# A change to a kernel

A Trainium2 kernel in Tile. Each change is traced through the code before it is run; then its result is given, and at the end why.

## The inputs

From the reference program:

~~~python
D_MODEL = 2048
BATCH = 1
SEQ = 256
DEPTH = 1
DEC_BATCH = 8
DEC_SEQ = 4
PAST_LEN = 2048
PAGE_SIZE = 128
MIX_WIDTH = D_MODEL
HEAD_DIM = 128
A_WIDTH = MIX_WIDTH // 2
A_HEADS = A_WIDTH // HEAD_DIM
DILATED_CONFIGS = ((128, 1), (512, 4), (2048, 16))
A_BUF = max(w for w, _ in DILATED_CONFIGS)
B_WIDTH = MIX_WIDTH - A_WIDTH
B_HEADS = 4
B_DV = B_WIDTH // B_HEADS
B_DK = B_DV // 2
GATE_RANK = 16
GATE_TAU = 16.0
GLA_CHUNK = 64
D_FF = 4 * D_MODEL
RMS_EPS = 1e-6
N_IN = 3 * A_WIDTH + 2 * B_HEADS * B_DK + 2 * B_WIDTH + GATE_RANK
kernel_name = "hymba_dilated_gla_decoder_step"
_drawn_inputs = setup_inputs
def setup_inputs(seed: int = 0) -> dict:
    key = jax.random.key(seed)
    ks = jax.random.split(key, 16)
    lb = min(A_BUF, PAST_LEN)
    nrm = jax.random.normal
    f32 = jnp.float32
    return {
        "x_prompt": nrm(ks[0], (BATCH, SEQ, D_MODEL), f32),
        "x_sample": nrm(ks[1], (DEC_BATCH, DEC_SEQ, D_MODEL), f32),
        "cache_win_k": nrm(ks[2], (DEPTH, DEC_BATCH, lb, A_HEADS, HEAD_DIM), f32),
        "cache_win_v": nrm(ks[3], (DEPTH, DEC_BATCH, lb, A_HEADS, HEAD_DIM), f32),
        "state_gla": nrm(ks[4], (DEPTH, DEC_BATCH, B_HEADS, B_DK, B_DV), f32),
        "attn_norm_g": 1.0 + 0.02 * nrm(ks[5], (DEPTH, D_MODEL), f32),
        "w_in": nrm(ks[6], (DEPTH, D_MODEL, N_IN), f32) * D_MODEL ** -0.5,
        "q_norm_g": 1.0 + 0.02 * nrm(ks[7], (DEPTH, HEAD_DIM), f32),
        "k_norm_g": 1.0 + 0.02 * nrm(ks[8], (DEPTH, HEAD_DIM), f32),
        "w_gate2": nrm(ks[9], (DEPTH, GATE_RANK, B_HEADS * B_DK), f32) * GATE_RANK ** -0.5,
        "b_gate": 0.1 * nrm(ks[10], (DEPTH, B_HEADS * B_DK), f32),
        "gla_norm_g": 1.0 + 0.02 * nrm(ks[11], (DEPTH, B_HEADS, B_DV), f32),
        "w_out": nrm(ks[12], (DEPTH, MIX_WIDTH, D_MODEL), f32) * MIX_WIDTH ** -0.5,
        "mlp_norm_g": 1.0 + 0.02 * nrm(ks[13], (DEPTH, D_MODEL), f32),
        "w_up": nrm(ks[14], (DEPTH, D_MODEL, D_FF), f32) * D_MODEL ** -0.5,
        "w_down": nrm(ks[15], (DEPTH, D_FF, D_MODEL), f32) * D_FF ** -0.5,
    }
def setup_inputs(seed=0):
    import zlib
    import numpy as np
    out = dict(_drawn_inputs(seed))
    spreads = {}
    factors = {'q_norm_g': 8.0, 'k_norm_g': 2.695, 'gla_norm_g': 6.646, 'mlp_norm_g': 3.189}
    for name, (base, spread) in spreads.items():
        noise = np.random.default_rng([zlib.crc32(name.encode()), seed]).standard_normal(out[name].shape)
        drawn = base * np.exp(spread * noise) if base else spread * noise
        out[name] = __import__('jax').numpy.asarray(drawn.astype(out[name].dtype))
    for name, factor in factors.items():
        out[name] = (out[name] * factor).astype(out[name].dtype)
    return out
~~~

## The kernel

This version passes the check below. Parts that the changes do not touch are left out, as marked.

~~~python
from collections import deque
from contextlib import ExitStack
import numpy as np
import concourse.bass as bass
import concourse.tile as tile
from concourse import mybir
from concourse._compat import with_exitstack
from concourse.masks import make_identity
import concourse._compat as _compat
def _warn_once_fixed(msg, *args, **kwargs):
    kwargs.pop("level", None)
_compat.warn_once_per_call_stack = _warn_once_fixed
_compat.log.warn_once_per_call_stack = _warn_once_fixed
try:
    import concourse.bass as _b
    _b.log.warn_once_per_call_stack = _warn_once_fixed
except Exception:
    pass
F32 = mybir.dt.float32
F32R = mybir.dt.float32r
BF = mybir.dt.bfloat16
U8 = mybir.dt.uint8
AF = mybir.ActivationFunctionType
OP = mybir.AluOpType
AX = mybir.AxisListType.X
PSUM = bass.MemoryType.PSUM
D = 2048
NP = 256
NS = 32
NT = NP + NS
DFF = 8192
KT = D // 128
SC = 128 ** -0.5
EPS = 1e-6
NKEY = 7 * 128 + 32
def _mult(d):
    d = np.asarray(d)
    return ((d >= 0) * ((d <= 128).astype(int) + ((d % 4 == 0) & (d <= 512)) + ((d % 16 == 0) & (d <= 2048))))
def _constants():
    i = np.arange(128)
    same = (i[:, None] // 64) == (i[None, :] // 64)
    upto = ((i[:, None] <= i[None, :]) & same) / 16.0
    after = ((i[:, None] > i[None, :]) & same) / 16.0
# ... lines 44 to 72 left out
class Clock:
    ENG = {"PE": "PE", "DVE": "DVE", "Activation": "ACT", "Pool": "POOL", "SP": "SP"}
    def __init__(self):
        self.t = {"PE": 0.0, "DVE": 0.0, "ACT": 0.0, "POOL": 0.0, "SP": 0.0, "bus": 0.0}
        self.wr, self.rd, self.order, self.free = {}, {}, {}, {}
        self.mode = None
        self.on = True
    @staticmethod
    def region(ap):
        dims = [tuple(d) for d in ap.ap]
        size = 2 if ap.dtype == BF else 1 if ap.dtype == U8 else 4
        row = 1
        for n in list(ap.tensor.shape)[1:]:
            row *= n
        p0, f0 = divmod(ap.offset, max(row, 1))
        f1 = f0 + 1 + sum((n - 1) * st for st, n in dims[1:] if st > 0)
        if str(ap.tensor._space).endswith(bass.MemoryType.PSUM):
            return p0, p0 + dims[0][1], 0, 1 << 20
        return p0, p0 + dims[0][1], f0 * size, f1 * size
    @staticmethod
    def tile_of(x):
        ap = getattr(x, "bass_ap", None)
        return ap if ap is not None and hasattr(ap.tensor, "tag") else None
    @staticmethod
    def over(log, r, eng):
        return max((t for q, t, e in log if e != eng and q[0] < r[1] and r[0] < q[1] and q[2] < r[3] and r[2] < q[3]),
                   default=0.0)
    def slot(self, tensor):
        n = tensor.name
        if n not in self.free:
            line = self.order.setdefault(str(tensor.cap_key), [])
            bufs = tensor.bufs or tensor.tag_meta.bufs
            old = line[-bufs] if len(line) >= bufs else None
            self.free[n] = self.last(old) if old else 0.0
            line.append(n)
        return self.free[n]
    def last(self, n):
        return max((t for log in (self.wr, self.rd) for _, t, _ in log.get(n, ())), default=0.0)
    def room(self, key, bufs, n=1):
        line = self.order.get(key, [])
        return max((self.last(line[-bufs + i]) for i in range(n) if len(line) >= bufs - i > 0), default=0.0)
    def ready(self, ap):
        return self.over(self.wr.get(ap.tensor.name, ()), self.region(ap), None)
    def cost(self, i, eng, ins, outs):
        op = str(i.opcode)
        n = 1
        for ap in (*ins, *outs):
            k = 1
            for st, c in list(ap.ap)[1:]:
                k *= c
            n = max(n, k)
        ps = any(str(ap.tensor._space).endswith(bass.MemoryType.PSUM) for ap in (*ins, *outs))
        small = sum(1 for ap in ins[1:] if all(c == 1 for _, c in list(ap.ap)[1:]))
        if eng == "ACT":
            return (67 if ps else 95) + 0.833 * n + (100 if small else 0) + (110 if len(outs) > 1 else 0)
        if eng == "DVE":
            if "Reciprocal" in op:
                return 60 + 6.3 * n
            if len(ins) - small == 1 and len(outs) == 1 and not ps and "Reduce" not in op:
                return 75 + 0.53 * n
            return 75 + 1.04 * n + (55 if small else 0)
# ... lines 134 to 136 left out
    def matmul(self, i, ins, outs):
        x, w = ins[0], ins[1]
        n = 1
        for st, c in list(x.ap)[1:]:
            n *= c
        m = 1
        for st, c in list(w.ap)[1:]:
            m *= c
        k = list(w.ap)[0][1]
        if x.dtype == F32R:
            c, tiled = max(13 + n / 2.4, m + 5), None
        elif x.dtype == BF:
            c, tiled = n / 2.4 + 3, None
        elif getattr(i, "is_transpose", False) or "ranspose" in str(getattr(i, "perf_mode", "")):
            c, tiled = max(n / 2.4 + 3, 0.85 * m), None
        else:
            tiled = (32 if m <= 32 else 64 if m <= 64 else 128, 32 if k <= 32 else 64 if k <= 64 else 128)
            c = max(4 * n / 2.4 + 4, 1.7 * m) * tiled[0] / 128 * tiled[1] / 128
            tiled = None if tiled == (128, 128) else tiled
        if tiled != self.mode:
            c, self.mode = c + 100, tiled
        return c
    def note(self, i):
# ... lines 160 to 168 left out
        for a, r in regions[0]:
            start = max(start, self.over(self.wr.get(a.tensor.name, ()), r, eng))
        for a, r in regions[1]:
            n = a.tensor.name
            start = max(start, self.slot(a.tensor), self.over(self.wr.get(n, ()), r, eng),
                        self.over(self.rd.get(n, ()), r, eng))
        if "DMA" in str(i.opcode):
# ... lines 176 to 178 left out
            self.t[eng], eng = start + 100, None
            self.t["bus"] = max(self.t["bus"], start + 500) + size * 4 / 290
            end = self.t["bus"] + 1800
        else:
            self.t[eng] = start + (self.matmul(i, ins, outs) if eng == "PE" else self.cost(i, eng, ins, outs))
            end = self.t[eng] + (200 if eng == "PE" else 130)
        for log, rs in ((self.rd, regions[0]), (self.wr, regions[1])):
            for a, r in rs:
                was = log.setdefault(a.tensor.name, [])
                was[:] = [x for x in was if not (r[0] <= x[0][0] and x[0][1] <= r[1] and r[2] <= x[0][2]
                                                 and x[0][3] <= r[3])][-40:]
                was.append((r, end, eng))
@with_exitstack
def layer(ctx, tc, clk, x_prompt, x_sample, cache_k, cache_v, state, g1, w_in, qg, kg, w_gate2, b_gate,
# ... lines 193 to 205 left out
    cst = ctx.enter_context(tc.tile_pool(name="cst", bufs=1))
    drp = ctx.enter_context(tc.tile_pool(name="drp", bufs=1, space=bass.MemoryType.DRAM))
    qdr = drp.tile([2, 32, 512], F32, name="qdr")
    wp = ctx.enter_context(tc.tile_pool(name="wp", bufs=3))
# ... lines 210 to 212 left out
    def act_copy(out, in_, scale=None):
        if scale is None:
            nc.scalar.activation(out, in_, AF.Copy)
        else:
            nc.scalar.activation(out, in_, AF.Identity, scale=scale)
    def evac(out, in_, scale=None):
        if clk.t["ACT"] <= clk.t["DVE"] + 200:
            act_copy(out, in_, scale)
        elif scale is None:
            nc.vector.tensor_copy(out, in_)
        else:
            nc.vector.tensor_scalar(out, in_, scale, None, op0=OP.mult)
# ... lines 225 to 230 left out
    SPLIT = [0]
    def pair_units(w, c0, kgs):
        u = []
        for g in kgs:
            u.append(len(units))
            units.append((w[:, 4 * g:4 * g + 4, c0:c0 + 256], 1024))
        return u
    def split_half():
        n, i = divmod(nxt["split"], 2)
        w = units[n][1]
        if i == 0:
            wtile[n] += [wpool[0].tile([128, w if w == 1024 else 512], F32R, name=x, tag=x, bufs=wpool[2])
                         for x in ("wh", "wl")]
        st, wh, wl = wtile[n]
        if w == 1024:
            st, wh, wl = (z[:, 512 * i:512 * i + 512] for z in (st, wh, wl))
        else:
            z = wh.rearrange("p (k c) -> p k c", c=32)[:, 8 * i:8 * i + 8]
            st = st[:, 128 * i:128 * i + 128].rearrange("p (k c) -> p k c", c=16)
            wh, wl = z[:, :, 0:16], z[:, :, 16:32]
        act_copy(wh, st)
        nc.vector.tensor_tensor(wl, st, wh.bitcast(F32), op=OP.subtract)
        if i:
            wtile[n] = wtile[n][1:]
        nxt["split"] += 1
    def split_some():
        n, i = divmod(nxt["split"], 2)
        if i or not SPLIT[0] or units[n][1] != 1024:
            split_half()
            return
        st, wh, wl = *wtile[n], *(wpool[0].tile([128, 1024], F32R, name=x, tag=x, bufs=wpool[2]) for x in ("wh", "wl"))
        act_copy(wh, st)
        nc.vector.tensor_tensor(wl, st, wh.bitcast(F32), op=OP.subtract)
        wtile[n] = [wh, wl]
        nxt["split"] += 2
    def split_to(u):
        while nxt["split"] < 2 * u + 2:
            split_half()
    wpool = [wp, 3, 3]
    def advance(u, c=1):
        while True:
            if nxt["split"] < min(2 * len(units), 2 * (u + SPLIT[0]) + c + 1) and nxt["split"] < 2 * nxt["load"]:
                split_some()
            elif nxt["load"] < len(units) and nxt["load"] < nxt["split"] // 2 + wpool[1]:
                feed()
            else:
                break
    def feed():
        n = nxt["load"]
        src, w = units[n]
        st = wpool[0].tile([128, 1024], F32, name="st", tag="st", bufs=wpool[1])
        nc.sync.dma_start(st[:, :w].rearrange("p (k c) -> p k c", k=src.shape[1]), src)
        wtile[n] = [st]
        nxt["load"] += 1
    gens = deque()
    slot = [0]
    MOST = [5]
    def spawn(g, wait=1):
        gens.append([g, wait])
    def pump(most=None):
        slot[0] += 1
        n = 0
        for _ in range(len(gens)):
            g = gens.popleft()
            if g[1] > 0:
                g[1] -= 1
            elif n < (most or MOST[0]):
                try:
                    r = next(g[0])
                except StopIteration:
                    continue
                if r is not None:
                    n += 1
                    g[1] = r
            gens.append(g)
        while late and clk.t["DVE"] < clk.t["PE"] + ROOM + slack[0]:
            late.popleft()()
        return n
    late = deque()
    done = {}
    def wait_for(*keys):
        while not all(k in done for k in keys):
            yield None
    def need(*aps, sd=0):
        while not rush and max([clk.ready(a) for a in aps] + [clk.room(sdk[0], 3, sd)]) > clk.t["PE"] + slack[0]:
            yield None
    def calm(eng="DVE", *aps):
        while not rush and (clk.t[eng] > clk.t["PE"] + ROOM + slack[0]
                            or max([clk.ready(a) for a in aps], default=0) > max(clk.t[eng], clk.t["PE"]) + 100 + slack[0]):
            yield None
    ROOM = 1500
    slack, sdk = [0.0], [None]
    def until(ok):
        n = 0
        while not ok():
            if not pump(9):
                slack[0] += 200
            n += 1
            assert n < 10000, [g[0].__name__ for g in gens]
        slack[0] = 0.0
    def force(key):
        until(lambda: key in done)
    rush = []
    def store(dst, src):
        def g():
            yield 0
            nc.sync.dma_start(dst, src)
            stores[0] -= 1
            yield 0
        stores[0] += 1
        spawn(g(), 1)
    stores = [0]
    def drain():
        rush.append(True)
        while gens:
            g = gens.popleft()
            g[1] = 0
            try:
                next(g[0])
            except StopIteration:
                continue
            gens.append(g)
    mmp = []
    def gemm_pair(us, kgs, x, done, before=None, after=None, nk=4):
        ps = [None, None]
        for i, (u, g) in enumerate(zip(us, kgs)):
            split_to(u)
            advance(u)
            if before:
                before(i)
            xh, xl = x[g]
            wh, wl = wtile[u]
            wh = wh.rearrange("p (k c) -> p k c", k=nk)
            wl = wl.rearrange("p (k c) -> p k c", k=nk)
            for c in range(2):
                if i == 0:
                    ps[c] = mmp[0].tile([128, 512], F32, name="mm", tag="mm")
                o = ps[c][:, :NT]
                for k in range(nk):
                    a = slice(c * 128, c * 128 + 128)
                    mm(o, wh[:, k, a], xh[:, k], start=(i == 0 and k == 0), stop=False)
                    mm(o, wh[:, k, a], xl[:, k], start=False, stop=False)
                    mm(o, wl[:, k, a], xh[:, k], start=False, stop=(i == len(us) - 1 and k == nk - 1))
                if i == len(us) - 1:
                    done(c, ps[c])
                if c and after:
                    after(i)
                pump()
            del wtile[u]
        mmp.reverse()
    cf = cst.tile([128, 424], F32, name="cf")
    upto, after = cf[:, 0:128], cf[:, 128:256]
    uptos, afters, ind = cf[:, 256:288], cf[:, 288:416], cf[:, 416:424]
    ident = cst.tile([128, 128], F32, name="ident")
    make_identity(nc, ident)
    cnt = cst.tile([128, 384 + NKEY], BF, name="cnt")
    cp, cs = cnt[:, 0:384], cnt[:, 384:]
    cmk = cst.tile([128, 288], U8, name="cmk")
    vecs = cst.tile([128, 41], F32, name="vecs")
    g1T, g2T, glaT = vecs[:, 0:16], vecs[:, 16:32], vecs[:, 32:40]
    qgT = vecs[:, 40:41]
    kgB = cst.tile([128, 128], F32, name="kgB")
    w2b = cst.tile([128, 512], F32, name="w2b")
    gaT = cst.tile([128, 384], F32, name="gaT")
    qss = cst.tile([128, 8, 2], F32, name="qss")
    qrs = cst.tile([128, 8, 2], F32, name="qrs")
    qsss = cst.tile([32, 8], F32, name="qsss")
    qgB = cst.tile([32, 128], F32, name="qgB")
    xsp = [None]
    def load_xs(t):
        xsp[0] = t
        for g in range(4):
            nc.sync.dma_start(t[32 * g:32 * g + 32], xs[:, 512 * g:512 * g + 512])
    kss = cst.tile([128, 8, 3], F32, name="kss")
    def rstd_(pool, out, ssq, inv, tag, eps=None):
        shp = list(ssq.shape)
        m = pool.tile(shp, F32, name=tag + "m", tag=f"r_{tag}m", bufs=1)
        y = pool.tile(shp, F32, name=tag + "y", tag=f"r_{tag}y", bufs=1)
        t = pool.tile(shp, F32, name=tag + "t", tag=f"r_{tag}t", bufs=1)
# ... lines 410 to 420 left out
    def rstd(*args):
        for _ in rstd_(*args):
            pass
# ... lines 424 to 437 left out
    FC = 8
# ... lines 439 to 446 left out
    act = ctx.enter_context(tc.tile_pool(name="act", bufs=1))
    pm = ctx.enter_context(tc.tile_pool(name="pm", bufs=3, space=PSUM))
    ph1 = ExitStack()
    phg = ExitStack()
    mixp = ph1.enter_context(tc.tile_pool(name="mixp", bufs=1, side="right"))
    kvp = ph1.enter_context(tc.tile_pool(name="kvp", bufs=6, side="right"))
    sp = ph1.enter_context(tc.tile_pool(name="sp", bufs=1, side="right"))
    pp = ph1.enter_context(tc.tile_pool(name="pp", bufs=2, side="right"))
    gp = phg.enter_context(tc.tile_pool(name="gp", bufs=2, side="right"))
    pt = ph1.enter_context(tc.tile_pool(name="pt", bufs=3, space=PSUM))
    po = ph1.enter_context(tc.tile_pool(name="po", bufs=1, space=PSUM))
    mmp.append(pm)
    def side(name="sd"):
        t = pt.tile([128, 512], F32, name=name, tag="sd")
        sdk[0] = str(t.tensor.cap_key)
        return t
    blk = ((0, 128), (128, 256), (256, 288))
    warm = pp.tile([128, 512], BF, name="warm", tag="raw", bufs=3)
    nc.vector.memset(warm, 0.0)
    xn = []
    for i in range(4):
        t = kvp.tile([128, 2, 512], F32, name="xn", tag="kv")
        nc.sync.dma_start(t, xp[:, 512 * i:512 * i + 512].rearrange("(a p) c -> p a c", a=2))
        if i == 0:
            vr = sp.tile([16, 128], F32, name="vr", tag="on")
            nc.sync.dma_start(vr, g1[0].rearrange("(k p) -> k p", p=128))
            load_xs(sp.tile([128, 1024], F32, name="xsp", tag="sb")[:, :512])
# ... lines 474 to 476 left out
    for i in range(4):
        if i % 2 == 0:
            n0 = kvp.tile([128, 2, 512], F32, name="xn0", tag="kv").rearrange("p a b -> p (a b)")
            nc.sync.dma_start(n0[:32], xs[:, 512 * i:512 * i + 1024])
        xn[i] += (n0[:32, i % 2 * 512:i % 2 * 512 + 512],)
    vr2 = pp.tile([128, NT], F32, name="vr2", tag="raw", bufs=3)[:, :128]
# ... lines 483 to 487 left out
    nc.gpsimd.dma_start(cf, c_f)
    nc.gpsimd.memset(w2b, 0.0)
    for i in (0, 16):
        nc.gpsimd.dma_start(w2b[i:i + 16], w_gate2[0])
    nc.gpsimd.dma_start(w2b[32:33], b_gate)
    for src, c, w in ((c_p, cp, 384), (c_s, cs, NKEY)):
        t = sp.tile([128, 1024], F32, name="ct", tag="sb")
# ... lines 495 to 498 left out
    def halves(i):
        return [act.tile([128, 4, NT], F32R, name=n, tag=f"{n}{i}") for n in ("hi", "lo")]
    hx = [halves(i) for i in range(4)]
    ssx = sp.tile([128, 3, 4], F32, name="ssx")
    vx = sp.tile([128, 3], F32, name="vx")
    rsx = sp.tile([128, 3], F32, name="rsx")
    rB1 = sp.tile([128, NT], F32, name="rB1")
# ... lines 506 to 511 left out
    nc.vector.memset(ssx, 0.0)
    nc.vector.memset(gaT, 1.0)
    nc.vector.memset(kss, 1.0)
    def turn(ps, kt, parts):
        g, r = divmod(kt, 4)
        nc.tensor.transpose(ps[:, 256 - 32 * g:384 - 32 * g], xsp[0][:, 128 * r:128 * r + 128], ident)
        for a in range(2):
            nc.tensor.transpose(ps[:, 128 * a:128 * a + 128], parts[a], ident)
    def turn_x(kt):
        ps = side()
        turn(ps, kt, [t[:, kt % 4 * 128:kt % 4 * 128 + 128] for t in xn[kt // 4][:2]])
        hi, lo = (z[:, kt % 4] for z in hx[kt // 4])
        act_copy(hi, ps[:, :NT], scale=g1T[:, kt:kt + 1])
        nc.vector.scalar_tensor_tensor(lo, ps[:, :NT], g1T[:, kt:kt + 1], hi.bitcast(F32),
                                       op0=OP.mult, op1=OP.subtract)
    mixa = mixb = None
    def gen_rms():
        nonlocal mixa, mixb
        for i in range(4):
            for a, t in enumerate(xn[i]):
                n = t.shape[0]
                jk = mixp.tile([128, 8 * NT], F32, name="jk", tag="mixb" if a == 1 else "mixa")[:n, :512]
# ... lines 534 to 540 left out
        mixa = mixp.tile([128, 8, NT], F32, name="mixa", tag="mixa")
        mixb = mixp.tile([128, 8, NT], F32, name="mixb", tag="mixb")
        nc.vector.tensor_reduce(vx, ssx, axis=AX, op=OP.add)
        yield from rstd_(sp, rsx, vx, 1.0 / D, "x")
        nc.vector.tensor_scalar(vx, vx, EPS / D, EPS * EPS, op0=OP.mult, op1=OP.add)
        yield from need(rsx, vr2, sd=2)
        ps = side()
        nc.tensor.transpose(ps[:, :25], vr2[:25], ident[:25, :25])
        nc.vector.tensor_copy(vecs[:, 16:41], ps[:, :25])
        ps = side()
        for a, (lo, hi) in enumerate(blk):
            n = hi - lo
            nc.tensor.transpose(ps[:, lo:hi], rsx[:n, a:a + 1].to_broadcast([n, 128]), ident[:n, :n])
        nc.vector.tensor_copy(rB1, ps[:, :NT])
        done["rB1"] = True
        kv_load(RING - 1)
        yield 0
    qsam = sp.tile([128, 8, 32], F32, name="qsam")
    ksam = sp.tile([128, 8, 32], F32, name="ksam")
    vnew = sp.tile([128, 2, 128], F32, name="vnew")
    vst = sp.tile([128, 4, 256], F32R, name="vst")
    kst = sp.tile([128, 4, 128], F32R, name="kst")
    Qz = [sp.tile([128, 160], F32, name=f"Qz{i}") for i in range(2)]
    PzA = sp.tile([128, 4 * 128 + 32], F32, name="PzA")
    PzB = sp.tile([128, 3 * 128 + 32], F32, name="PzB")
    for z in (*Qz, PzA, PzB):
        nc.gpsimd.memset(z, 0.0)
    PT = sp.tile([128, 7, 128], F32, name="PT")
    PTn = sp.tile([128, 32], F32, name="PTn")
    sden = sp.tile([128, 8], F32, name="sden")
    scr = sp.tile([128, 6, 32], F32, name="scr")
    kv_items = [(src, half, b, i) for half in range(2) for src in (kc, vc) for b in range(8) for i in range(4)]
    kv_items[80:80] = [(None, 0, b, 0) for b in range(8)]
    kv_tile = {}
    kv_n, kv_used = [0], [0]
    RING = 6
    def kv_load(upto_):
        while kv_n[0] < len(kv_items) and kv_n[0] <= upto_:
            src, half, b, i = kv_items[kv_n[0]]
            t = kvp.tile([128, 2, 512], F32, name="kvt", tag="kv")
            if src is None:
                t = kv_tile[kv_n[0]] = t.rearrange("p a b -> p (a b)").rearrange("p (h v) -> p h v", h=4)
                nc.sync.dma_start(t, state[0, b].rearrange("h k v -> k h v"))
                kv_n[0] += 1
                continue
            c = slice(half * 512, half * 512 + 512)
            if i < 2:
                nc.sync.dma_start(t, src[b, 1536:2048, c].rearrange("(s p) c -> p s c", s=4)[:, 2 * i:2 * i + 2])
            else:
                v = src[b, 0:1536, c].rearrange("(u i r) c -> u i r c", u=3, r=16)
                for u in range(2 if i == 2 else 1):
                    nc.sync.dma_start(t[:, u], v[2 * (i - 2) + u, :, 0:4])
            kv_tile[kv_n[0]] = t
            kv_n[0] += 1
    KV0, KVR, SLACK = 18, 1.5, 2.5
    due = [KV0]
    def pace(n):
        while slot[0] < due[0] and not rush:
            yield None
        due[0] = max(due[0], slot[0] - SLACK) + n * KVR
    def gen_kv():
        it = 0
        for half in range(2):
            h0 = 4 * half
            yield from wait_for(("qs", half))
            nc.sync.dma_start(qdr[half], qn[half])
            S = [po.tile([128, 512], F32, name="S", tag="so")]
            qr, kTd = {}, {}
            def qz(b):
                nc.vector.tensor_copy(Qz[b % 2][:, :128].rearrange("p (j c) -> p j c", j=4)[:, :, 28:32],
                                      qsam[:, h0:h0 + 4, 4 * b:4 * b + 4])
            def rep(b):
                qr[b] = sp.tile([128, 4, 128], F32, name="qr", tag="qr", bufs=2)
                nc.sync.dma_start(qr[b].rearrange("p j c -> p (j c)"),
                                  qdr[half, 4 * b:4 * b + 4][None].to_broadcast([32, 4, 512]))
                qz(b)
            def scores(t, k, b):
                for j in range(4):
                    c = t[:, 128 * j:128 * j + 128]
                    nc.vector.scalar_tensor_tensor(c, c, 1.0, qr[b][:, j], op0=OP.mult, op1=OP.mult,
                                                   accum_out=scr[:, k, 8 * j + b:8 * j + b + 1])
            def dense(b):
                kT = kTd.pop(b)
                for j in range(4):
                    w = 32 * j + 28 - 4 * b
                    mm(S[0][32 * j:32 * j + 32, 384:512], Qz[b % 2][:, w:w + 32], kT[:, j],
                       start=(b == 0), stop=(b == 7), skip_group_check=True)
            rep(0)
            yield 0
            for b in range(8):
                if half == 1 and b == 4:
                    while late and not rush:
                        yield None
                    yield from gen_gs(it)
                    it += 8
                    qz(b)
                for i in range(4):
                    yield from pace(1)
                    while late and not rush:
                        yield None
                    if i == 3:
                        yield from need(kTd[b], Qz[b % 2])
                    elif i == 1:
                        yield from need(kv_tile[it][:, 1], sd=1)
                    kv_load(it + RING - 1)
                    t = kv_tile.pop(it)
                    if i == 1:
                        kTd[b] = sp.tile([128, 4, 128], F32, name="kTd", tag="kTd", bufs=2)
                        ps = side()
                        for j in range(4):
                            nc.tensor.transpose(ps[:, 128 * j:128 * j + 128], t[:, 1, 128 * j:128 * j + 128], ident)
                        act_copy(kTd[b], ps.rearrange("p (j c) -> p j c", j=4))
                        if b < 7:
# ... lines 654 to 656 left out
                    for s in range(2 if i in (0, 2) else 1):
                        k = (0, 2, 3, 5)[i] + s
                        late.append(lambda t=t[:, s], k=k, b=b: scores(t, k, b))
                    it += 1
                    kv_used[0] = it
                    yield 0
            while late:
                if rush:
                    late.popleft()()
                else:
                    yield None
            done["qk", half] = True
            ex = []
            for i in range(2):
                ex.append(sp.tile([128, 4, 128], F32, name="ex", tag="qr", bufs=2))
# ... lines 672 to 676 left out
            yield from wait_for(*[("k", h0 + j) for j in range(4)])
            yield from need(*ex, qsam[:, h0:h0 + 4], ksam[:, h0:h0 + 4], sd=1)
            S.append(side())
            for i in range(2):
# ... lines 681 to 685 left out
            sb = sp.tile([128, 1024], F32, name="sb", tag="sb")
# ... lines 687 to 689 left out
            yield 0
            yield from calm("DVE", sb)
            nc.vector.tensor_reduce(mx, sb[:, :NKEY], axis=AX, op=OP.max)
            nc.vector.tensor_scalar(mx, mx, -1.0, None, op0=OP.mult)
            nc.scalar.activation(sb[:, :NKEY], sb[:, :NKEY], AF.Exp, bias=mx)
            yield 0
            yield from calm("DVE", sb)
            nc.vector.scalar_tensor_tensor(sb[:, :NKEY], sb[:, :NKEY], 1.0, cs, op0=OP.mult, op1=OP.mult,
                                           accum_out=den)
            nc.vector.reciprocal(rec, den)
            yield 0
            yield from need(sb, sd=2)
            for s0, ns in ((0, 4), (4, 4)):
                ps = side()
# ... lines 704 to 713 left out
            def put(b, part):
                ns = 4 - part
                nc.vector.tensor_copy(
                    (PzA, PzB)[part][:, :128 * ns].rearrange("p (j c) -> p j c", c=32)[:, :, 28:32],
                    PT[:, 4 * part:4 * part + ns].rearrange("p s (j c) -> p (s j) c", c=32)[:, :, 4 * b:4 * b + 4])
# ... lines 719 to 721 left out
            O = po.tile([128, 512], F32, name="O", tag="so")
            for b in range(8):
                yield from pace(4)
                yield from need(PzA, PzB, *(kv_tile[it + i] for i in range(4)))
                for part in range(2):
                    ts = (kv_tile.pop(it), kv_tile.pop(it + 1))
                    it += 2
                    Pz = (PzA, PzB)[part]
                    for s in range(4 - part):
                        for j in range(4):
                            w = 128 * s + 32 * j + 28 - 4 * b
                            mm(O[32 * j:32 * j + 32, 0:128], Pz[:, w:w + 32],
                               ts[s // 2][:, s % 2, 128 * j:128 * j + 128],
                               start=(b == 0 and part == 0 and s == 0), stop=False, skip_group_check=True)
                kv_load(it + RING - 1)
                kv_used[0] = it
# ... lines 738 to 741 left out
            yield from wait_for(*[("v", h0 + j) for j in range(4)])
            yield from need(PTn, vnew[:, half])
            for j in range(4):
                r = slice(32 * j, 32 * j + 32)
                mm(O[r, 0:128], PTn[r], vnew[r, half], start=False, stop=True, skip_group_check=True)
            on = sp.tile([128, 128], F32, name="on", tag="on")
            act_copy(on, O[:, 0:128], scale=rec)
            yield 0
            yield from need(on, sd=1)
            ps = side()
            nc.tensor.transpose(ps[:, :128], on, ident)
# ... lines 753 to 756 left out
    jnk = pp.tile([128, 128], F32, name="jnk", bufs=1)
    qh = [None]
    raws = deque()
    def raw():
        if len(raws) == 3:
            force(raws.popleft())
        t = pp.tile([128, NT], F32, name="raw", tag="raw", bufs=3)
        raws.append(id(t))
        keep.append(t)
        return t
    keep = []
    def tr3(src):
        ps = side()
        for a, (lo, hi) in enumerate(blk):
            nc.tensor.transpose(ps[:hi - lo, 128 * a:128 * a + 128], src[:, lo:hi], ident)
        done[id(src)] = True
        return ps
    def scaled(out, ps):
        for a in range(2):
            evac(out[:, a], ps[:, 128 * a:128 * a + 128], rsx[:, a:a + 1])
    def gen_q(h):
        j, half = h % 4, h // 4
        yield from wait_for("rB1", *([("qk", 0)] if half else []))
        if half not in qn:
            qn[half] = sp.tile([128, 4, 128], F32, name="qn", tag="kTd", bufs=2)[0:32].rearrange("p j d -> p (j d)")
        q, n = qT[h], qn[half]
        yield from need(q, sd=1)
        ps = tr3(q)
        for a in range(2):
# ... lines 786 to 790 left out
        if j == 3:
# ... lines 792 to 800 left out
            yield 0
            yield from need(n, sd=1)
            ps = side()
            for i in range(4):
# ... lines 805 to 807 left out
            yield 0
            yield from calm()
            yield from rstd_(pp, o, qss[:, h0:h0 + 4], 1.0 / 128, "q", vx[:, None, 0:2].to_broadcast([128, 4, 2]))
            nc.vector.tensor_scalar(o, o, SC, None, op0=OP.mult)
            done["qr", half] = True
    knat = pp.tile([128, 3, 2, 128], F32, name="knat", bufs=1)
    nc.gpsimd.memset(knat[:, 2], 0.0)
    def gen_k(hp, krs):
        yield from wait_for("rB1", *([("k", 2 * hp - 1)] if hp else []))
        kn = knat
        for jj in range(2):
            yield from need(krs[jj], sd=1)
            ps = tr3(krs[jj])
            evac(kn[:, 0:2, jj], ps[:, 0:256].rearrange("p (a d) -> p a d", a=2))
# ... lines 822 to 827 left out
        kr3 = pp.tile([128, 2, 3], F32, name="kr3")
        yield from rstd_(pp, kr3, kss[:, 2 * hp:2 * hp + 2], 1.0 / 128, "k", vx[:, None].to_broadcast([128, 2, 3]))
        yield 0
        yield from calm()
        for jj in range(2):
            for a in range(3):
# ... lines 834 to 840 left out
        for jj in range(2):
            h = 2 * hp + jj
            yield from need(kn, sd=1)
            ps = side()
            for a in range(3):
                nc.tensor.transpose(ps[:, 128 * a:128 * a + 128], kn[:, a, jj], ident)
            kp = pp.tile([128, 256], F32, name="kp", tag="kp", bufs=2)
# ... lines 848 to 852 left out
    def gen_p(h, kp):
        yield from wait_for(("qr", h // 4), *([("p", h - 1)] if h else []))
        yield from need(qT[h], kp, sd=1)
        q = qT.pop(h)
        ps = side()
        mm(ps[:, 0:128], q[:, 0:128], kp[:, 0:128], start=True, stop=True)
        mm(ps[:, 128:384], q[:, 128:256], kp, start=True, stop=True)
        pb = pp.tile([128, 384], F32, name="pb", tag="pb", bufs=1)
        st = pp.tile([128, 8], F32, name="stt")
        nc.vector.scalar_tensor_tensor(pb, cp, 1e30, ps[:, :384], op0=OP.mult, op1=OP.min)
        seg = (slice(0, 128), slice(128, 384))
        for a in range(2):
            nc.vector.tensor_reduce(st[:, a:a + 1], pb[:, seg[a]], axis=AX, op=OP.max)
        nc.vector.scalar_tensor_tensor(st[:, 2:4], st[:, 0:2], -1.0, qrs[:, h], op0=OP.mult, op1=OP.mult)
        for a in range(2):
            nc.scalar.activation(pb[:, seg[a]], pb[:, seg[a]], AF.Exp, bias=st[:, 2 + a:3 + a],
                                 scale=qrs[:, h, a:a + 1])
        yield 0
        yield from calm("DVE", pb)
        for a in range(2):
            nc.vector.scalar_tensor_tensor(pb[:, seg[a]], pb[:, seg[a]], 1.0, cp[:, seg[a]], op0=OP.mult,
# ... lines 874 to 877 left out
        yield 0
        yield from need(pb, sd=1)
        ps = side()
        for i in range(3):
            nc.tensor.transpose(ps[:, 128 * i:128 * i + 128], pb[:, 128 * i:128 * i + 128], ident)
        PTp[h] = pp.tile([128, 3, 128], F32, name="PTp", tag="PTp", bufs=4)
        evac(PTp[h], ps[:, :384].rearrange("p (i c) -> p i c", i=3))
        done["p", h] = True
        yield 0
    def gen_v(h, vr_):
        hp, jj = divmod(h, 2)
        if hp:
            yield from wait_for(("pv", 2 * hp - 2), ("pv", 2 * hp - 1))
        yield from need(vr_, sd=1)
        ps = tr3(vr_)
        if jj == 0:
            vnat[hp] = pp.tile([128, 2, 2, 128], F32, name="vnat", tag="vnat", bufs=1)
        vn = vnat[hp]
        scaled(vn[:, :, jj], ps)
        r = slice(32 * (h % 4), 32 * (h % 4) + 32)
        nc.vector.tensor_scalar(vnew[r, h // 4], ps[0:32, 256:384], rsx[0:32, 2:3], None, op0=OP.mult)
        store(osv[:, h * 128:h * 128 + 128], vnew[r, h // 4])
        done["v", h] = True
        if jj == 1:
            c = slice(hp * 256, hp * 256 + 256)
            store(opv[:, :, c], vn.rearrange("p a j d -> p a (j d)"))
        yield 0
        yield from wait_for(("p", h))
        yield from need(PTp[h], vn, sd=1)
        P = PTp.pop(h)
        ps = side()
        mm(ps[:, 0:256], vn[:, 0, jj], P[:, 0:2], start=True, stop=False)
        mm(ps[:, 128:256], vn[:, 1, jj], P[:, 2], start=False, stop=True)
        evac(mixa[:, h, 0:256], ps[:, 0:256])
        done["pv", h] = True
        yield 0
    E, Ei, ef, la, qd, ki, ke, vn_b, attT, sS = {}, {}, {}, {}, {}, {}, {}, {}, {}, {}
    qds = gp.tile([128, 4, 32], F32, name="qds", bufs=1)
    els = gp.tile([128, 4, 8], F32, name="els", bufs=1)
    dec = gp.tile([128, 4, 4], F32, name="dec", bufs=1)
    attS = gp.tile([64, 4, 32], F32, name="attS", bufs=1)
    nc.gpsimd.memset(attS, 0.0)
    attB = []
    for i in range(2):
        t = gp.tile([128, 256], F32, name=f"attB{i}", bufs=1)
        nc.gpsimd.memset(t, 0.0)
        attB.append(t)
    la_ = gp.tile([128, 3, 256], F32, name="la", bufs=1)
    nc.gpsimd.memset(la_[:, 2], 0.0)
    e_open = [0]
    def gen_z(p):
        yield from wait_for("ga")
        if p:
            yield from wait_for(("dec", 1), ("att", 0), ("att", 1))
        la[p] = la_
        for a, (lo, hi) in enumerate(blk):
            n = hi - lo
            while e_open[0]:
                yield None
            yield from calm()
            yield from need(gaT, w2b, sd=1)
            ps = side()
            mm(ps[:, :256], gaT[:, lo:lo + 128], w2b[:, 256 * p:256 * p + 256], start=True, stop=True)
            zm = gp.tile([128, NT], F32, name="zm", tag="sg", bufs=2)
            ze = gp.tile([128, NT], F32, name="ze", tag="sg", bufs=2)
            zm, ze = zm[:, :256], ze[:, :256]
            nc.vector.tensor_scalar(zm[:n], ps[:n, :256], 0.0, None, op0=OP.min)
            nc.vector.scalar_tensor_tensor(ze[:n], zm[:n], 2.0, ps[:n, :256], op0=OP.mult, op1=OP.subtract)
            nc.scalar.activation(ze[:n], ze[:n], AF.Exp)
            nc.scalar.activation(ze[:n], ze[:n], AF.Ln, bias=1.0)
            nc.vector.tensor_tensor(la[p][:n, a], zm[:n], ze[:n], op=OP.subtract)
            yield 0
        for i in range(2):
            h = 2 * p + i
            c = slice(128 * i, 128 * i + 128)
            if p:
                yield from wait_for(("gla", h - 2))
            yield from need(la[p], sd=1)
            ps = side()
            for a, (lo, hi) in enumerate(blk):
                n = hi - lo
                mm(ps[:, lo:hi], la[p][:, a, c], (upto, upto, uptos)[a], start=True, stop=True)
            E[h] = gp.tile([128, NT], F32, name="E", tag="E", bufs=2)
            Ei[h] = gp.tile([128, NT], F32, name="Ei", tag="Ei", bufs=2)
            nc.scalar.activation(E[h], ps[:, :NT], AF.Exp)
            nc.scalar.activation(Ei[h], ps[:, :NT], AF.Exp, scale=-1.0)
            nc.vector.tensor_copy(els[:, h], E[h][:, 259:288:4])
            nc.vector.tensor_copy(dec[:, h], E[h][:, 63:256:64])
            nc.vector.tensor_tensor(E[h], E[h], rB1, op=OP.mult)
            nc.vector.tensor_tensor(Ei[h], Ei[h], rB1, op=OP.mult)
            yield 0
            yield from need(la[p], sd=1)
            ps = side()
            for a, (lo, hi) in enumerate(blk):
                mm(ps[:, 128 * a:128 * a + 128], (after, after, afters)[a], la[p][:, a, c],
                   start=True, stop=True)
            ef[h] = gp.tile([128, 3, 128], F32, name="ef", tag="ef", bufs=2)
            nc.scalar.activation(ef[h][:, 0:2], ps[:, 0:256].rearrange("p (a d) -> p a d", a=2), AF.Exp)
            nc.scalar.activation(ef[h][:32, 2], ps[:32, 256:384], AF.Exp)
            done["dec", h] = True
            yield 0
    def gen_kb(h, kr):
        yield from need(kr, sd=1)
        ps = tr3(kr)
        f = ef.pop(h)
        ke[h] = gp.tile([128, 2, 128], F32, name="ke", tag="ke", bufs=2)
        for a in range(2):
            nc.vector.scalar_tensor_tensor(ke[h][:, a], ps[:, 128 * a:128 * a + 128], rsx[:, a:a + 1], f[:, a],
                                           op0=OP.mult, op1=OP.mult)
        f = f[:32, 2]
        nc.vector.scalar_tensor_tensor(f, ps[:32, 256:384], rsx[:32, 2:3], f, op0=OP.mult, op1=OP.mult)
        act_copy(kst[0:32, h], f)
        nc.vector.tensor_copy(kst[32:64, h], kst[0:32, h])
        nc.vector.tensor_tensor(kst[64:96, h], f, kst.bitcast(F32)[0:32, h], op=OP.subtract)
        yield 0
        yield from need(qd[h], ki[h], sd=1)
        ps = side()
        q, k = qd[h], ki.pop(h)
# ... lines 996 to 999 left out
        A = attB[h % 2]
# ... lines 1001 to 1005 left out
    def gen_vb(h, i, vr_):
        yield from need(vr_, sd=1)
        ps = tr3(vr_)
        if i == 0:
            vn_b[h] = gp.tile([128, 2, 256], F32, name="vnb", tag="vnb", bufs=2)
# ... lines 1011 to 1018 left out
    def gen_rb(h, i, m, e):
        yield from calm("ACT", m)
        nc.scalar.activation(e, m, AF.Exp, scale=-1.0)
        yield 0
        yield from calm("DVE", e)
        nc.vector.tensor_scalar(e, e, 1.0, None, op0=OP.add)
        nc.vector.reciprocal(e, e)
        yield 0
        yield from calm("DVE")
        nc.vector.scalar_tensor_tensor(m, m, glaT[:, 2 * h + i:2 * h + i + 1], e, op0=OP.mult, op1=OP.mult)
        done["rb", h, i] = True
        e_open[0] -= 1
        yield 0
    def gen_gla(h):
        yield from wait_for(("att", h), ("vb", h, 0), ("vb", h, 1), *([("gla", h - 1)] if h else []))
        k, v, q, A, e = ke.pop(h), vn_b.pop(h), qd.pop(h), attB[h % 2], dec[:, h]
        yield from need(k, v, sd=2)
        yield from calm()
        S = gp.tile([128, 4, 256], F32, name="S", tag="S", bufs=1)
        dl = [side(), side()]
# ... lines 1039 to 1051 left out
        store(out_ps[0, 0, h], S[:, 3])
        yield from need(S, A, q, sd=1)
        ps = side()
        for a in range(2):
# ... lines 1056 to 1061 left out
        on = gp.tile([128, 2, 256], F32, name="onb", tag="onb", bufs=1)
        st = gp.tile([128, 4], F32, name="gst")
# ... lines 1064 to 1066 left out
        yield 0
        yield from calm("DVE", st)
        yield from rstd_(gp, st[:, 2:4], st[:, 0:2], 1.0 / 256, "g")
        for a in range(2):
            nc.vector.tensor_scalar(on[:, a], on[:, a], st[:, 2 + a:3 + a], None, op0=OP.mult)
        yield 0
        yield from wait_for(("rb", h, 0), ("rb", h, 1))
        yield from need(on, sd=1)
        ps = side()
        for i in range(2):
# ... lines 1077 to 1083 left out
    def gen_gs(it):
        yield from wait_for(("vb", 3, 0), ("vb", 3, 1), ("att", 3))
        os_ = po.tile([128, 512], F32, name="os", tag="os")
        kz = sp.tile([128, 1024], F32R, name="kz", tag="sb").rearrange("p (i h c) -> p i h c", i=2, h=4)
        def prep(b):
            nc.vector.tensor_copy(Qz[b % 2][:, :128].rearrange("p (j c) -> p j c", j=4)[:, :, 28:32],
                                  qds[:, :, 4 * b:4 * b + 4])
            act_copy(kz[0:96, b % 2], kst[0:96], scale=ind[0:96, b:b + 1])
# ... lines 1092 to 1094 left out
        for b in range(8):
            Q, z = Qz[b % 2], kz[0:96, b % 2]
            t = kv_tile.pop(it + b)
            yield from pace(1)
            yield from need(Q, t, z, vst, sd=2)
            yield from calm()
            if b < 7:
                prep(b + 1)
# ... lines 1103 to 1122 left out
    def gen_gsn(os_):
        yield from wait_for(("gla", 3))
        on = gp.tile([128, 2, 256], F32, name="onb", tag="onb", bufs=1)
        st = gp.tile([128, 4], F32, name="gst")
# ... lines 1127 to 1129 left out
        yield 0
        yield from need(on[:, 0], sd=1)
        ps = side()
        for i in range(2):
# ... lines 1134 to 1140 left out
    def done_in(kind, i):
        def f(c, ps):
            if kind == "q":
                h = 2 * i + c
                if h % 4 == 0:
                    if h:
                        force(("p", 3))
                    qh[0] = pp.tile([128, 4, NT], F32, name="qh", tag="qh", bufs=1)
# ... lines 1149 to 1180 left out
            else:
# ... lines 1182 to 1185 left out
                e = gp.tile([128, NT], F32, name="sg", tag="sg", bufs=2)
# ... lines 1187 to 1205 left out
    def gen_turn():
        for kt in range(4, 16):
            if kt % 4 == 0:
                split_to(kt // 4)
            turn_x(kt)
            if kt == 15:
                SPLIT[0] = 2
            if kt % 2:
                yield 0
        spawn(gen_rms(), 1)
# ... lines 1216 to 1223 left out
    for kind, i, us in plan:
        if kind == "ga":
# ... lines 1226 to 1228 left out
            ps = pm.tile([128, 512], F32, name="mm", tag="mm")
            o = ps[:32, :NT]
            for k in range(KT):
                for x in hx[k // 4]:
                    mm(o, w[:, k], x[:, k % 4], start=(k == 0 and x is hx[0][0]),
                       stop=(k == KT - 1 and x is hx[3][1]))
            force("rB1")
            nc.vector.tensor_tensor(gaT[0:32, :NT], ps[:32, :NT], rB1[:32], op=OP.mult)
            done["ga"] = True
            pump()
        else:
            last = us[-1] == plan[-1][2][-1]
            gemm_pair(us, range(4), hx, done_in(kind, i),
                      after=(lambda n: spawn(gen_mix(n), 2)) if last else None)
    until(lambda: ("m", 0) in done and ("m", 1) in done and not stores[0])
    phg.close()
    p2 = ctx.enter_context(tc.tile_pool(name="p2", bufs=1))
    x1T = p2.tile([128, KT, NT], F32, name="x1T")
    xq = {}
    def x_load(i):
        if i < 8:
            c = slice(256 * i, 256 * i + 256)
            xq[i] = p2.tile([128, 2, 256], F32, name="xq", tag="xq", bufs=2)
            nc.sync.dma_start(xq[i], xp[:, c].rearrange("(a p) c -> p a c", a=2))
    def gen_x():
        for i in range(8):
            t = xq.pop(i)
            for c in range(2):
                k = 2 * i + c
                yield from wait_for(("sum", k))
                yield from need(t, xsp[0], sd=1)
                yield from calm()
                ps = side("xt")
                turn(ps, k, [t[:, a, 128 * c:128 * c + 128] for a in range(2)])
# ... lines 1263 to 1267 left out
    def done_sum(n, i):
        def g(c, ps):
            k = 2 * i + c
            if n == 0:
                evac(x1T[:, k], ps[:, :NT])
                done["sum", k] = True
            else:
                nc.vector.tensor_tensor(x1T[:, k], ps[:, :NT], x1T[:, k], op=OP.add)
        return g
    load_xs(p2.tile([128, 512], F32, name="xsp"))
# ... lines 1278 to 1287 left out
    p3 = ctx.enter_context(tc.tile_pool(name="p3", bufs=1))
    pm2 = ctx.enter_context(tc.tile_pool(name="pm2", bufs=3, space=PSUM))
    pt2 = ctx.enter_context(tc.tile_pool(name="pt2", bufs=2, space=PSUM))
    wpool[:] = [ctx.enter_context(tc.tile_pool(name="wp2", bufs=4)), 4, 4]
    mmp[:] = [pm2, pm]
    MOST[0] = 9
    ones = p3.tile([128, 128], F32, name="ones")
    nc.vector.memset(ones, 1.0)
    f = [[p3.tile([128, 4, NT], F32R, name=f"f_{n}{i}") for n in ("hi", "lo")] for i in range(4)]
    acc = p3.tile([128, NT], F32, name="acc")
    rB = p3.tile([128, NT], F32, name="rB")
    def done_out(i):
        def g(c, ps):
# ... lines 1301 to 1308 left out
            else:
                sq = p3.tile([128, NT], F32, name="sq", tag="sq", bufs=2)
# ... lines 1311 to 1315 left out
    def gen_norm():
        yield 2
        ps = pt2.tile([128, 512], F32, name="nrm", tag="t")
        mm(ps[:, :NT], ones, acc, start=True, stop=True)
        rstd(p3, rB, ps[:, :NT], 1.0 / D, "f")
        done["rB"] = True
        yield 0
    spawn(gen_norm())
    u = [halves(i) for i in range(4)]
    def done_up(c0, j):
        def f(c, ps):
            k = (c0 % 2) * 8 + 2 * j + c
            force("rB")
            b = p3.tile([128, NT], F32, name="b", tag="b", bufs=3)
            nc.vector.scalar_tensor_tensor(b, ps[:, :NT], 0.0, rB, op0=OP.max, op1=OP.mult)
            hi, lo = (z[:, k % 4] for z in u[k // 4])
            nc.scalar.activation(hi, b, AF.Square)
            nc.scalar.activation(b, b, AF.Square)
            nc.vector.tensor_tensor(lo, b, hi.bitcast(F32), op=OP.subtract)
        return f
    def gen_y(k):
        yield 0
        yo = p3.tile([128, 3, 128], F32, name="yo", tag="yo", bufs=2)
        ps = pt2.tile([128, 512], F32, name="yt", tag="t")
        for a, (lo, hi) in enumerate(blk):
            nc.tensor.transpose(ps[:hi - lo, 128 * a:128 * a + 128], x1T[:, k, lo:hi], ident)
        act_copy(yo[:, 0:2], ps[:, 0:256].rearrange("p (a c) -> p a c", a=2))
        nc.vector.tensor_copy(yo[:32, 2], ps[:32, 256:384])
        s = slice(128 * k, 128 * k + 128)
        nc.sync.dma_start(yp[:, s].rearrange("(a p) c -> p a c", a=2), yo[:, 0:2])
        nc.sync.dma_start(ys[:, s], yo[:32, 2])
        yield 0
    def done_down(c0, j):
        def f(c, ps):
            x = x1T[:, 2 * j + c]
            nc.vector.tensor_tensor(x, ps[:, :NT], x, op=OP.add)
            if c0 == FC - 1:
                spawn(gen_y(2 * j + c))
        return f
# ... lines 1355 to 1360 left out
_INS = ["x_prompt", "x_sample", "cache_win_k", "cache_win_v", "state_gla", "attn_norm_g", "w_in",
        "q_norm_g", "k_norm_g", "w_gate2", "b_gate", "gla_norm_g", "w_out", "mlp_norm_g", "w_up", "w_down"]
_OUTS = [(1, 256, 2048), (8, 4, 2048), (1, 1, 256, 8, 128), (1, 1, 256, 8, 128), (1, 1, 4, 128, 256),
         (1, 8, 4, 8, 128), (1, 8, 4, 8, 128), (1, 8, 4, 128, 256)]
def kernel(**inputs):
# ... lines 1366 to 1370 left out
    args = [nc.dram_tensor(n, a.shape, mybir.dt.from_np(a.dtype), kind="ExternalInput").ap()
            for n, a in arrays.items()]
    args += [nc.dram_tensor(f"out_{i}", s, F32, kind="ExternalOutput").ap() for i, s in enumerate(_OUTS)]
    clk = Clock()
    def noted(i):
        clk.note(i)
        return i
    nc.push_inst_callback(noted)
    with tile.TileContext(nc) as tc:
        layer(tc, clk, *args)
        clk.on = False
    r = run_bass_kernel_spmd(nc, [arrays], core_ids=[0])
    return tuple(r.results[0][f"out_{i}"] for i in range(len(_OUTS)))
~~~

## The check

Each version is built for the chip and then run in the instruction-level simulator with its race detector on. The run must end, and the outputs must be finite and agree with the reference within bounds. A version can fail by a data race, a semaphore race, a deadlock, NaN or inf, wrong values, a read of memory that it has not written, or a refusal by the build. The simulator fills memory that was never written with NaN and refuses most reads of bytes that still belong to an earlier tile. Tile gives a tile its slot at its first write; tiles of one tag take their slots in the order in which the code first writes them, while other ready work may be reordered; a deadlock over slots is found when the kernel is built. The race detector takes semaphore waits and drains, with what follows from them, as order. Queue order serves between TensorE's matmuls and transposes, except in the row-tile case below; on another engine it does not order a compute instruction's write after an earlier compute instruction's read, whatever the distance. It also counts as data races, when nothing orders them, two engines on one PSUM bank and 32-partition quadrant, reads included; two matmuls from different row tiles of one tiling mode into one bank and quadrant; and two Pool instructions in which different Q7 cores both read or both write the same 16 partitions, the cores being counted from each operand's start partition. A wait on an engine's compute instruction covers its earlier compute instructions. Most reads of SBUF or PSUM bytes last written under another tensor's name are refused, padding included.

## Change 1, to the kernel above

~~~diff
--- before.py
+++ after.py
@@ -290,6 +290,7 @@
     def pump(most=None):
         slot[0] += 1
         n = 0
+        clear(2 * ROOM if slot[0] > due[0] else 0)
         for _ in range(len(gens)):
             g = gens.popleft()
             if g[1] > 0:
@@ -303,9 +304,11 @@
                     n += 1
                     g[1] = r
             gens.append(g)
-        while late and clk.t["DVE"] < clk.t["PE"] + ROOM + slack[0]:
+        clear(ROOM)
+        return n
+    def clear(room):
+        while late and clk.t["DVE"] < clk.t["PE"] + room + slack[0]:
             late.popleft()()
-        return n
     late = deque()
     done = {}
     def wait_for(*keys):
@@ -592,12 +595,12 @@
                     nc.sync.dma_start(t[:, u], v[2 * (i - 2) + u, :, 0:4])
             kv_tile[kv_n[0]] = t
             kv_n[0] += 1
-    KV0, KVR, SLACK = 18, 1.5, 2.5
+    KV0, KVR = 22, 1.5
     due = [KV0]
     def pace(n):
         while slot[0] < due[0] and not rush:
             yield None
-        due[0] = max(due[0], slot[0] - SLACK) + n * KVR
+        due[0] += n * KVR
     def gen_kv():
         it = 0
         for half in range(2):
~~~

### Trace

1. Hunks in order.
- Hunk 1a: `pump` calls `clear(2 * ROOM if slot[0] > due[0] else 0)` before stepping generators; it touches `late`, hence `scores` on "kv" tiles, `qr`, `scr`.
- Hunk 1b: the trailing loop becomes `clear(ROOM)`, same condition; `clear` is defined after `pump`.
- Hunk 2: `KV0` 18 to 22, `SLACK` removed, `due[0] += n * KVR`. It changes when `gen_kv` and `gen_gs` emit, touching tags "kv" (6), "qr" (2), "kTd" (2), "sd" (3), "so", "sb", and `Qz`.
No shape, index or pool size changes.

2. Names. `clear`, `late`, `ROOM`, `slack` and `due` are closure names bound before `gen_turn` and the `plan` loop, where pumping starts among the printed lines. No printed line outside hunk 2 uses `SLACK`.

3. New pacing. Before, `max(due[0], slot[0] - SLACK)` limited catch-up. Now `due` runs 22, 23.5, 25, ... whatever the delay. Half 0 has 32 K items (48 units) and 8 V steps (48 units), so `due` ends at 118. After a wait such as `wait_for(("qs", half))`, `pace` lets one item through per pump until `due` overtakes `slot`. Emission order moves; Tile derives semaphores from the traced order, so the question is whether trace order still matches the dataflow.

4. Does a faster K loop overwrite a "kv" slot whose `scores` are untraced? Each trip runs `while late and not rush: yield None` before `kv_load(it + RING - 1)`. At it=0 items 0..5 are loaded; at it=1 item 6 takes item 0's slot, after item 0's lambdas have left `late`. At it=17, item 22 replaces item 16 likewise; at it=31, item 36 replaces item 30. The wait depends on `late` being empty, so the extra `clear` only meets it sooner.

5. `qr` and `scr`. `rep(b+1)` apparently sits under `if b < 7` at i == 1 (lines 654 to 656 are left out). With two slots `qr[b+1]` replaces `qr[b-1]`, whose scores were emptied before (b, 0). The early `clear` runs lambdas appended in an earlier pump, after their `rep(b)` was traced. `done["qk", half]` follows `while late`, so readers of `scr` come after all the accumulator writes. Each `scores` stays on VectorE, in place on an SBUF tile, in FIFO order.

6. Can the early `clear` split another generator's instruction pair? It runs between generator steps, where the trailing loop already ran in the previous pump; no `yield` points were added. `pump` called from `force` inside a `done` callback ran that loop too. The accumulator output belongs to the same builder call as its op.

7. Tag "kTd" is shared with `qn`. `gen_q` allocates `qn[1]` only after `wait_for(("qk", 0))`, when `kTd[7]` of half 0 is allocated. Order: `qn[0]`, `kTd[0..7]`, `qn[1]`, `kTd[0..7]`. `kTd[1]` replaces `qn[half]`, read by `nc.sync.dma_start(qdr[half], qn[half])` right after the `("qs", half)` wait, ahead of the loop. These gates are keys, independent of pace.

8. `Qz`, "sb" and "so". `gen_gs` runs inline through `yield from gen_gs(it)` at half 1, b=4, after `late` empties; it=64+16=80 matches `kv_items[80:80]`. It waits for `("vb", 3, 0), ("vb", 3, 1), ("att", 3)` before allocating `kz`, and `qz(b)` rebuilds afterwards. If it arrives earlier it holds items 80..84 loaded but traces nothing; no other printed code allocates "kv" after the opening `xn` tiles. `S`, `O` and `sb` follow one another within a single generator.

9. Tag "sd", three banks. `S.append(side())` is consumed before the `yield 0` at line 690, by lines that are left out. The printed `side()` users in `gen_kv` write and evacuate within one step, so a different interleave holds no bank across others' allocations. `dense` and the `O` matmuls use `po` banks that no other generator writes; groups at partitions 32j lie in separate quadrants, which the Trainium skill page "PSUM — Partial Sum Buffer" treats as independent.

10. Trace-time stalls. `raw()` and `force(("p", 3))` pump until keys appear; `slot` advances on each pump and `slack` grows by 200 on idle pumps, so `pace`, `need` and `clear` all open, far below `n < 10000`. `due` now grows by fixed amounts only, so it stays near the earlier schedule or ahead of it. The gate for `gen_mix` and the closing of `ph1` are partly left out; the printed `until(... ("m", 0) ... ("m", 1) ... not stores[0])` precedes `phg.close()`.

11. Forecast. No printed line shows a certain fault; only emission timing changes. The riskiest access is the DMA into a reused "kv" slot at the faster catch-up rate, closed by `while late and not rush`. A slot deadlock from a new interleave in the omitted lines remains the leading residual risk, with a stale-tile read behind it. The version is expected to pass.

Verdict before the run: it passes the check (chance of passing: 84 in 100).

### Result

The version deadlocked.

~~~text
DeadlockException: Deadlock detected!
Tile zm_2360 (needed by I-2362, InstTensorScalarPtr from kernel.py::947) is waiting for a slot of tag 'sg' of pool 'gp' (bufs=2); all of that tag's slots are held by sg_1836, sg_1850.
Tile st_2371 (needed by I-2372, InstDMACopy from kernel.py::282) is waiting for a slot of tag 'st' (without tag= or offset=, a tile's tag is its name) of pool 'wp' (bufs=3); all of that tag's slots are held by st_2220, st_2273, st_2321.
If the tiles on a line above must be live at the same time, raise bufs= for their tag or give some of them another tag.
  line 1382, in kernel: with tile.TileContext(nc) as tc:
~~~

## Trying a fix

The first tile line says `zm_2360`, written by the `tensor_scalar` of `gen_z` at line 947, needs tag `sg` while `sg_1836` and `sg_1850` hold both slots. Those are gate tiles `e`, which `gen_rb` still has to use. `gen_z` tests `e_open[0]` first and may then park in `calm()` or `need(...)`. Gate tiles can open meanwhile, and nothing retests. `zm` then precedes their last uses in trace order. The second line, `st_2371` on tag `st`, is likely the weight stream stalled behind this. The likely trigger is `clear(2 * ROOM if slot[0] > due[0] else 0)`: it can push VectorE past the `ROOM` limit of `calm` before generators step, parking both generators longer. The repair must leave no yield between test and allocation; moving the test last does that and keeps the pacing.

~~~diff
--- before.py
+++ after.py
@@ -936,8 +936,8 @@
         for a, (lo, hi) in enumerate(blk):
             n = hi - lo
+            yield from calm()
+            yield from need(gaT, w2b, sd=1)
             while e_open[0]:
                 yield None
-            yield from calm()
-            yield from need(gaT, w2b, sd=1)
             ps = side()
             mm(ps[:, :256], gaT[:, lo:lo + 128], w2b[:, 256 * p:256 * p + 256], start=True, stop=True)
~~~

With `e_open[0]` zero at the allocation, both `sg` slots belong to finished tiles, and `zm` and `ze` have their last use before the next `yield 0`. `calm` and `need` are timing tests only, so their result may go stale safely. `gen_rb` waits for nothing that `gen_z` supplies, so the new wait can end. The residual risk is a later `gen_z` under some left-out `force`, or another slot conflict hidden behind this one. Chance of passing: 82 in 100.

The patched version passed the check.

The run confirms that the guard, moved alone, ends the deadlock for the check; the patched version was not run on a chip. It does not show that `2 * ROOM` was the trigger. The patch cures the fault and keeps the whole change; `gen_z` may wait longer while gates are open. "both `sg` slots belong to finished tiles" rests on the increment of `e_open[0]`, which is left out: a guess.

## Why change 1 failed

Tag "sg" has two slots, and `gen_z` may write it only while `e_open[0]` is zero. That rule comes from the code; of the counter's updates only `e_open[0] -= 1` is printed. In `gen_z` the yields of `calm()` and `need(gaT, w2b, sd=1)` lay between that test and the first write of `zm`, so gate tiles could take both slots in between. The passing kernel had the same stale guard, so only its timing kept it clear of the fault. Change 1 moved that timing in two ways, the larger room of the early `clear` and the new `due` schedule, and the run does not show which of them was needed.

On a chip. The build stops while the instructions are being ordered, so no program exists and nothing reaches a chip.

The trace in hindsight. No step visited `gen_z`, `gen_rb` or tag "sg". Step 1 listed only the tags of `gen_kv` and `gen_gs`, and never compared `2 * ROOM` (3000) with the `ROOM` (1500) in `calm`. Step 6 rested on "no `yield` points were added", assuming other generators are safe under any interleave; existing yields may now last a different number of pumps, since `calm` and `need` read `clk.t`, which `clear` and `pace` move.

Step 11 placed the residual deadlock "in the omitted lines"; the stale guard is printed. It also called the DMA into a reused "kv" slot the riskiest access, while the tag that failed was "sg", and its forecast of a pass was wrong. The counts of steps 3, 4, 7 and 8 (118, items 6, 22, 36, it=80) recount correctly but concern other tags.

To carry over. When a change shifts the emission timing of interleaved generators, list every tag that two generators, or a generator and a callback, share, not only those of the edited one. Check that no yield lies between a guard such as `while e_open[0]`, whose state another generator or a callback can change back meanwhile, and the first write it protects, unless the guard is tested again after the yield or the slot is claimed at the test.
